# A change to a kernel

A Trainium2 kernel in Tile. Each change is traced through the code before it is run; then its result is given, and at the end why.

## The inputs

From the reference program:

~~~python
D_MODEL = 1024
BATCH = 1
SEQ = 512
DEPTH = 2
HEAD_DIM = 64
N_Q_HEADS = 8
N_KV_HEADS = 2
GQA_GROUP = N_Q_HEADS // N_KV_HEADS
WINDOW = 128
ROPE_THETA = 10000.0
RET_HEADS = 4
RET_QK_DIM = 128
RET_V_DIM = 2 * RET_QK_DIM
RET_CHUNK = 128
RET_THETA = 10000.0
D_FF = 4 * D_MODEL
EPS = 1e-6
ATT_Q = N_Q_HEADS * HEAD_DIM
ATT_KV = N_KV_HEADS * HEAD_DIM
RET_QK = RET_HEADS * RET_QK_DIM
RET_V = RET_HEADS * RET_V_DIM
SPLIT_SIZES = (ATT_Q, ATT_KV, ATT_KV, RET_QK, RET_QK, RET_V, RET_V, D_MODEL, D_MODEL)
W_IN = sum(SPLIT_SIZES)
SPLIT_POINTS = tuple(int(v) for v in np.cumsum(SPLIT_SIZES)[:-1])
GRID_W = 64
CTX_LEN = 256
D_MIX = D_MODEL
D_MLSTM = D_MIX // 2
D_NA = D_MIX - D_MLSTM
H_MLSTM = D_MLSTM // HEAD_DIM
H_NA = D_NA // HEAD_DIM
N_GATE = 4 * H_MLSTM
D_IN = 4 * D_MLSTM + 3 * D_NA + N_GATE
MLSTM_CHUNK = 64
NA_ROWS_MAX = 8
NA_COLS = 16
D_FF_2 = 4 * D_MODEL
N_MOD = 6
ROPE_BASE = 10000.0
F_BIAS_LO = 3.0
F_BIAS_HI = 6.0
_drawn_inputs = setup_inputs
def setup_inputs(seed=0):
    out = dict(first_inputs(seed))
    for name, value in second_inputs(seed + 1).items():
        if name != "x":
            out[name + "_2"] = value
    return out
def setup_inputs(seed=0):
    import zlib
    import numpy as np
    out = dict(_drawn_inputs(seed))
    spreads = {}
    factors = {'sinks': 6.938,
     'norm1_g_2': 5.777,
     'mlstm_norm_g_2': 8.0,
     'rpb_2': 8.0,
     'norm2_g_2': 4.381,
     'final_g_2': 2.844}
    for name, (base, spread) in spreads.items():
        noise = np.random.default_rng([zlib.crc32(name.encode()), seed]).standard_normal(out[name].shape)
        drawn = base * np.exp(spread * noise) if base else spread * noise
        out[name] = jnp.asarray(drawn.astype(out[name].dtype))
    for name, factor in factors.items():
        out[name] = (out[name] * factor).astype(out[name].dtype)
    return out
~~~

## The kernel

This version passes the check below. Parts that the changes do not touch are left out, as marked.

~~~python
import itertools
import numpy as np
import concourse.bass as bass
from concourse import mybir
F32 = mybir.dt.float32
F32R = mybir.dt.float32r
AF = mybir.ActivationFunctionType
ALU = mybir.AluOpType
AX = mybir.AxisListType
PSUM = bass.MemoryType.PSUM
NEG = -1.0e30
EPS = 1e-6
T = 512
D = 1024
KT = 8
NU = 53
FF = 4096
Z_IN = 6912
def host_constants():
    c = {}
    c["c_id"] = np.eye(128, dtype=np.float32)
    pos = np.arange(T, dtype=np.float64)
# ... lines 23 to 30 left out
    ret = np.stack([np.cos(ang), np.sin(ang) * sgn[:, None]], 1)
    c["c_rot"] = np.concatenate([rope, ret], 1).astype(np.float32)
    q = np.arange(128)[:, None]
    k = np.arange(256)[None]
    rel = q + 128 - k
    c["c_band"] = np.where((rel >= 0) & (rel < 128), 0.0, NEG).astype(np.float32)
    lg = np.log(1.0 - 2.0 ** (-5.0 - np.arange(4)))
    j = np.arange(128)[:, None]
    i = np.arange(T)[None]
    d = np.where(i >= j, np.exp(lg[:, None, None] * np.maximum(i - j, 0)[None]), 0.0)
    c["c_dec"] = np.ascontiguousarray((d * 128.0 ** -0.5).transpose(1, 0, 2)).astype(np.float32)
    tok = np.arange(T)
    invf = 10000.0 ** (-np.arange(16) / 16.0)
    ang = np.concatenate([invf[:, None] * (tok // 64)[None], invf[:, None] * (tok % 64)[None]], 0)
    ang = ang[p % 32]
    sgn = np.where((p % 64) < 32, -1.0, 1.0)
    c["c_axial"] = np.stack([np.cos(ang), np.sin(ang) * sgn[:, None]], 1).astype(np.float32)
    s = np.arange(128)[:, None]
    t = np.arange(128)[None]
    c["c_tri"] = np.stack([np.where(t >= s, 0.0, NEG), np.where(t <= s, 0.0, NEG)], 1).astype(np.float32)
    rst = np.ones((64, T))
    rst[:32, 0::128] = 0.0
    rst[32:, 127::128] = 0.0
    c["c_rst"] = rst.astype(np.float32)
    sel = np.zeros((64, 8, 128))
    for pr in range(4):
        for d in range(2):
            for m in range(128):
                sel[32 * d + 2 * pr + m // 64, 2 * pr + d, m] = 1.0
    c["c_sel"] = sel.astype(np.float32)
    qc = (np.arange(128) % 16)[:, None]
    def win(lo, kc):
        return np.where((kc >= lo) & (kc <= lo + 15), 0.0, NEG)
    def patch(c0, w):
        return np.tile(np.arange(c0, c0 + w), 8)[None]
    first = np.maximum(qc, 8)
    last = np.minimum(qc, 8)
    c["c_win"] = np.concatenate([win(first, patch(16, 16)), win(first, patch(8, 8)),
                                 win(qc, patch(0, 16)), win(qc, patch(16, 16)),
                                 win(last, patch(0, 16)), win(last, patch(16, 8))], 1).astype(np.float32)
    return c
def lay_out(a):
    r = np.pad(np.asarray(a), ((0, 0), (0, 0), (0, 0), (8, 8)))
    return np.ascontiguousarray(r[:, :, ::-1, ::-1])
def woven(main, nmain, side, nside):
    j = 0
    for i, _ in enumerate(main):
        while side is not None and j * nmain < (i + 1) * nside:
            j += 1
            if next(side, StopIteration) is StopIteration:
                side = None
        yield
    if side is not None:
        yield from side
def weave(main, nmain, side, nside):
    run(woven(main, nmain, side, nside))
def run(*gens):
    for g in gens:
        for _ in g:
            pass
def staged(n, *stages):
    for i in range(n + len(stages) - 1):
        for d in reversed(range(len(stages))):
            if 0 <= i - d < n:
                stages[d](i - d)
        yield
def chain(*gens):
    for g in gens:
        yield from g
class Net:
    def __init__(self, tc, A, out):
        self.tc = tc
        self.nc = tc.nc
        self.A = A
        self.out = out
        self.n = 0
        self.marks = None
    def mark(self, label):
        if self.marks is not None:
            self.marks.append((self.nc.next_id(), label))
    def nm(self, base):
        self.n += 1
        return f"{base}_{self.n}"
    def pool(self, name, bufs=1, space=None):
        if space is None:
            return self.tc.tile_pool(name=name, bufs=bufs)
        return self.tc.tile_pool(name=name, bufs=bufs, space=space)
    def t(self, pool, shape, dt=F32, tag=None, bufs=None):
        tag = tag or self.nm("t")
        kw = {} if bufs is None else {"bufs": bufs}
        return pool.tile(shape, dt, name=self.nm(tag), tag=tag, **kw)
    def u(self, n=T, dt=F32):
        return self.t(self.up, [128, T], dt, "u")[:, :n]
    def ps(self, tag):
        return self.t(self.pp[tag], [128, 512], F32, tag)
    def packed(self, n):
        while True:
            if n == T:
                yield self.u()
            else:
                two = self.u()
                yield two[:, 0:n]
                yield two[:, n : 2 * n]
    def pair(self, n):
        if n == T:
            return self.u(T, F32R), self.u(T, F32R)
        t = self.u(T, F32R)
        return t[:, 0:n], t[:, n : 2 * n]
    def split(self, src, n=T, into=None):
        nc = self.nc
        hi, lo = into or self.pair(n)
        nc.scalar.activation(hi, src, AF.Copy)
        nc.vector.tensor_tensor(lo, src, hi.bitcast(F32), op=ALU.subtract)
        return hi, lo
    def scaled_split(self, src, g):
        nc = self.nc
        hi, lo = self.pair(T)
        nc.scalar.activation(hi, src, AF.Copy, scale=g)
        nc.vector.scalar_tensor_tensor(lo, src, g, hi.bitcast(F32), op0=ALU.mult, op1=ALU.subtract)
        return hi, lo
    def w_load(self, ap, kt, cols):
        st = self.t(self.wp, [128, 2048], F32, "wst", 2)
        v = st[:, : kt * cols].rearrange("p (k c) -> p k c", k=kt)
        self.nc.sync.dma_start(out=v, in_=ap.rearrange("(k p) c -> p k c", p=128))
        return v
    def w_split(self, v, kt, cols):
        nc = self.nc
        hi = self.t(self.wp, [128, 1024], F32R, "whi", 3)
        lo = self.t(self.wp, [128, 1024], F32R, "wlo", 3)
        h = hi[:, : kt * cols].rearrange("p (k c) -> p k c", k=kt)
        l = lo[:, : kt * cols].rearrange("p (k c) -> p k c", k=kt)
        nc.scalar.activation(h, v, AF.Copy)
        nc.vector.tensor_tensor(l, v, h.bitcast(F32), op=ALU.subtract)
        return h, l
    def w_tiles(self, ap, kt):
        C = ap.shape[1]
        per = 2048 // (kt * 128)
        for c0 in range(0, C, per * 128):
            n = min(per * 128, C - c0)
            v = self.w_load(ap[:, c0 : c0 + n], kt, n)
            for j in range(0, n, 128):
                yield self.w_split(v[:, :, j : j + 128], kt, 128)
    def mm3(self, ps, wh, wl, xh, xl, first, last):
        mm = self.nc.tensor.matmul
        mm(out=ps, lhsT=wh, rhs=xh, start=first, stop=False)
        mm(out=ps, lhsT=wh, rhs=xl, start=False, stop=False)
        mm(out=ps, lhsT=wl, rhs=xh, start=False, stop=last)
    def gemm_t(self, w, xs, n, kt, order=None):
        wh, wl = w
        ps = self.ps("g")[:, :n]
        order = list(order or range(kt))
        for k in order:
            self.mm3(ps, wh[:, k], wl[:, k], xs[k][0], xs[k][1], k == order[0], k == order[-1])
        return ps
    def products(self, ap, xs, n, kt, sink, order=None):
        for i, w in enumerate(self.w_tiles(ap, kt)):
            sink(i, self.gemm_t(w, xs, n, kt, order))
            yield
    def tok_products(self, ap, xs, nb, evac):
        cols = ap.shape[1]
        kper = 1024 // cols
# ... lines 192 to 195 left out
        mm = self.nc.tensor.matmul
        for b in range(nb):
# ... lines 198 to 206 left out
            yield
    def sq_acc(self, acc, src, first, n=T):
        nc = self.nc
        if first:
            nc.scalar.activation(acc, src, AF.Square)
        else:
            s = self.u(n)
            nc.scalar.activation(s, src, AF.Square)
            nc.vector.tensor_tensor(acc, acc, s, op=ALU.add)
    def rstd_cols(self, col, v, n):
        nc = self.nc
        sh = list(col.shape)
        m, s, y = [self.t(self.sp, [128, 16], F32, f"rs{i}", 2)[:, : sh[1]] for i in range(3)]
        nc.vector.tensor_scalar(m, v, 1.0 / n, EPS, op0=ALU.mult, op1=ALU.add)
        nc.scalar.activation(s, m, AF.Sqrt)
        nc.vector.reciprocal(s, s)
        nc.vector.tensor_tensor(y, s, s, op=ALU.mult)
        nc.vector.tensor_tensor(y, y, m, op=ALU.mult)
        nc.vector.tensor_scalar(y, y, -0.5, 1.5, op0=ALU.mult, op1=ALU.add)
        nc.vector.tensor_tensor(col, s, y, op=ALU.mult)
    def tok_sums(self, ps, accs, nb):
        mm = self.nc.tensor.matmul
        for b in range(nb):
            for i, a in enumerate(accs):
                mm(out=ps[:, b : b + 1], lhsT=a[:, b * 128 : (b + 1) * 128], rhs=self.ones[:, 0:1],
                   start=i == 0, stop=i == len(accs) - 1)
    def bcast(self, ps, col, nb):
        for b in range(nb):
            self.nc.tensor.matmul(out=ps[:, b * 128 : (b + 1) * 128],
                                  lhsT=col[:, b : b + 1].broadcast_to([128, 128]),
                                  rhs=self.ident, start=True, stop=True)
    def rms_end(self, acc, square=False, n=T):
        nc = self.nc
        nb = n // 128
# ... lines 241 to 250 left out
        row = self.u(n)
        nc.vector.tensor_copy(row, pb[:, :n])
        return col, row
    def transposes(self, srcs, n):
        for k in range(KT):
            ps = self.ps("g")
            for b in range(n // 128):
                self.nc.tensor.transpose(ps[:, b * 128 : (b + 1) * 128],
                                         srcs[b][k // 4][:, (k % 4) * 128 : (k % 4 + 1) * 128], self.ident)
            yield k, ps[:, :n]
    def load_tokens(self, ap, n):
        srcs = []
        for b in range(n // 128):
            srcs.append([self.u(), self.u()])
            for c in range(2):
                self.nc.sync.dma_start(out=srcs[b][c], in_=ap[b * 128 : (b + 1) * 128, c * T : (c + 1) * T])
        return srcs
    def get_x(self, d, n=T):
        src = self.packed(n)
        xs = []
        for k in range(KT):
            xs.append(next(src))
            self.nc.sync.dma_start(out=xs[k], in_=d[k])
        return xs
    def put_x(self, xs, d):
        for k in range(KT):
            self.nc.sync.dma_start(out=d[k], in_=xs[k])
    def swap_dma(self, dst, src, kind):
        dma = self.nc.sync.dma_start
        if kind == 0:
            for b in range(4):
                dma(out=dst[32 * b : 32 * b + 32], in_=src[32 * (b ^ 1) : 32 * (b ^ 1) + 32])
        else:
            dma(out=dst[0:128:2], in_=src[1:128:2])
            dma(out=dst[1:128:2], in_=src[0:128:2])
    def rotate(self, ps, cos, sin, kind):
        nc = self.nc
        z, zs = self.u(), self.u()
        nc.scalar.activation(z, ps, AF.Copy)
        self.swap_dma(zs, z, kind)
        nc.vector.tensor_tensor(z, z, cos, op=ALU.mult)
        nc.gpsimd.tensor_tensor(zs, zs, sin, op=ALU.mult)
        nc.vector.tensor_tensor(z, z, zs, op=ALU.add)
        return z
    def key_pairs(self, z, p0, n):
        nc = self.nc
        h2, l2 = self.pair(n)
        src = z[p0 : p0 + 64]
        nc.scalar.activation(h2[0:64], src, AF.Copy)
        nc.scalar.activation(h2[64:128], src, AF.Copy)
        same = h2[p0 : p0 + 64].bitcast(F32)
        nc.vector.tensor_tensor(l2[0:64], src, same, op=ALU.subtract)
        nc.vector.tensor_tensor(l2[64:128], src, same, op=ALU.subtract)
        return h2, l2
    def query_stack(self, z, p0, n, perm=None):
        nc = self.nc
        qs = self.u(n, F32R)
        o = 64 - p0
        src = z[p0 : p0 + 64]
        a, b = qs[p0 : p0 + 64], qs[o : o + 64]
        if perm is not None:
            src, a, b = perm(src, False), perm(a, True), perm(b, True)
        nc.scalar.activation(a, src, AF.Copy)
        nc.vector.tensor_tensor(b, src, a.bitcast(F32), op=ALU.subtract)
        return qs
    def consts(self):
        nc, A = self.nc, self.A
        cp = self.cp
        self.ident = self.t(cp, [128, 128])
        nc.sync.dma_start(out=self.ident, in_=A["c_id"])
        self.ones = self.t(cp, [128, 1])
        nc.gpsimd.memset(self.ones, 1.0)
    def attention(self, zq, zk, av, sink8, ao):
        nc = self.nc
        V = nc.vector
        mm = nc.tensor.matmul
        keys, qs, pairs, units = {}, {}, {}, {}
        def prep(p):
            if p % 2 == 0:
                keys[p // 2] = self.key_pairs(zk, 64 * (p // 2), T)
            qs[p] = [self.query_stack(zq[p], 64 * j, T) for j in range(2)]
        def scores(i):
            p, b = divmod(i, 4)
            if i == 0:
                prep(0)
            if b == 0:
                pairs[p] = [self.t(self.bp, [128, 4, 2], F32, tag, 3) for tag in ("mx", "den")]
            if b == 2 and p < 3:
                prep(p + 1)
            kh, kl = keys[p // 2]
            nb = 1 if b == 0 else 2
            nk = 128 * nb
            k0 = (b + 1 - nb) * 128
            S = self.ps("s").rearrange("p (j k) -> p j k", j=2)
            mx, den = pairs[p][:2]
            ss = self.u().rearrange("p (j k) -> p j k", j=2)
            nm = self.t(self.bp, [128, 2], F32, "nm", 3)
            for j in range(2):
                lq = qs[p][j][:, b * 128 : (b + 1) * 128]
                mm(out=S[:, j, :nk], lhsT=lq, rhs=kh[:, k0 : k0 + nk], start=True, stop=False)
                mm(out=S[:, j, :nk], lhsT=lq, rhs=kl[:, k0 : k0 + nk], start=False, stop=True)
            for j in range(2):
                V.tensor_tensor_reduce(ss[:, j, :nk], S[:, j, :nk], self.band[:, 256 - nk :], 1.0,
                                       sink8[:, 2 * p + j : 2 * p + j + 1], ALU.add, ALU.max, mx[:, b, j : j + 1])
            V.tensor_scalar(nm, mx[:, b], -0.125, None, op0=ALU.mult)
            for j in range(2):
                nc.scalar.activation(ss[:, j, :nk], ss[:, j, :nk], AF.Exp, bias=nm[:, j : j + 1], scale=0.125,
                                     accum_out=den[:, b, j : j + 1])
            units[i] = (nb, k0, ss)
        def turn(i):
            nb, k0, ss = units[i]
            pt = self.ps("t")
            for c in range(nb):
                for j in range(2):
                    nc.tensor.transpose(pt[:, (2 * c + j) * 128 : (2 * c + j + 1) * 128],
                                        ss[:, j, c * 128 : (c + 1) * 128], self.ident)
            P = self.u()
            if i % 2 == 0:
                nc.scalar.activation(P[:, : 256 * nb], pt[:, : 256 * nb], AF.Copy)
            else:
                V.tensor_copy(P[:, : 256 * nb], pt[:, : 256 * nb])
            units[i] = (nb, k0, P)
        def values(i):
            p, b = divmod(i, 4)
            nb, k0, P = units[i]
            if b == 0:
                pairs[p].append(self.na_pair())
            po = pairs[p][2]
            g = 64 * (p // 2)
            for j in range(2):
                for c in range(nb):
                    mm(out=po[:, b, j], lhsT=P[:, (2 * c + j) * 128 : (2 * c + j + 1) * 128],
                       rhs=av[:, k0 // 128 + c, g : g + 64], start=c == 0, stop=c == nb - 1)
            if b == 3:
                mx, den, _ = pairs[p]
                V.tensor_tensor(mx, sink8[:, 2 * p : 2 * p + 2].unsqueeze(1).broadcast_to([128, 4, 2]), mx, op=ALU.subtract)
                nc.scalar.activation(mx, mx, AF.Exp, scale=0.125)
                V.tensor_tensor(den, den, mx, op=ALU.add)
                pairs[p] = self.na_norm(po, den, 4)
        def finish(i):
            if i % 4 == 3:
                self.na_finish(pairs[i // 4], 4, None, ao)
# ... lines 393 to 431 left out
    def silu_gate(self, ps, row):
        nc = self.nc
        z, s = self.u(), self.u()
        nc.vector.tensor_tensor(z, ps, row, op=ALU.mult)
        nc.scalar.activation(s, z, AF.Sigmoid)
        nc.gpsimd.tensor_tensor(z, z, s, op=ALU.mult)
        return z
    def sig_gate(self, ps, row):
        nc = self.nc
        z = self.u()
        nc.vector.tensor_tensor(z, ps, row, op=ALU.mult)
        nc.scalar.activation(z, z, AF.Sigmoid)
        return z
    def mlp(self, w1, w2, xs, n, done, parts=4):
        nc = self.nc
        F = FF // parts
        for q in range(parts):
            us = []
            def up(i, ps):
                r = self.u(n)
                nc.scalar.activation(r, ps, AF.Relu)
                nc.vector.tensor_tensor(r, r, ps, op=ALU.mult)
                us.append(self.split(r, n))
            yield from self.products(w1[:, q * F : (q + 1) * F], xs, n, KT, up)
            yield from self.products(w2[q * F : (q + 1) * F, :], us, n, F // 128, lambda m, ps: done(q, m, ps))
# ... lines 457 to 487 left out
    def final_norm(self, xs, acc, hx):
        _, row = self.rms_end(acc)
        yield
        acc = self.u()
        for k in range(KT):
            self.nc.vector.scalar_tensor_tensor(xs[k], xs[k], self.gm[:, 4, k : k + 1], row, op0=ALU.mult, op1=ALU.mult)
            self.sq_acc(acc, xs[k], k == 0)
            yield
        yield from self.modulate(xs, acc, self.mods[0], 0, 0, T, hx)
        self.put_x(xs, self.xd)
# ... lines 498 to 501 left out
        col, row = self.rms_end(acc)
# ... lines 503 to 513 left out
        def projections():
            for h in range(4):
                for o in (768, 1280):
                    yield from self.products(
                        w_in[:, o + 128 * h : o + 128 * h + 128], hs, T, KT,
                        lambda i, ps: qk.append(self.split(self.rotate(ps, rot[:, 2], rot[:, 3], 1))))
                v = self.t(self.bp, [128, 4, 256], F32, "rv", 4)
                vs.append(v)
                yield from self.tok_products(
                    w_in[:, 1792 + 256 * h : 2048 + 256 * h], hs, 4,
                    lambda b, ps: nc.scalar.activation(v[:, b], ps, AF.Copy, scale=col[:, b : b + 1]))
# ... lines 525 to 529 left out
        def ret_gates(h):
            return self.products(w_in[:, 2816 + 256 * h : 3072 + 256 * h], hs, T, KT,
                                 lambda i, ps: gates.append(self.silu_gate(ps, row)))
        def mix_gates(m):
            for o in (3840, 4864):
                yield from self.products(w_in[:, o + 128 * m : o + 128 * m + 256], hs, T, KT,
                                         lambda i, ps: sg.append(self.sig_gate(ps, row)))
        def ret(h):
            return self.retention(h, qk[2 * h], qk[2 * h + 1], vs[h], lambda: gates[2 * h : 2 * h + 2], rt)
# ... lines 539 to 543 left out
        mx = []
# ... lines 545 to 565 left out
        hs = []
        def add_mix(m, ps):
            nc.vector.tensor_tensor(xs[m], xs[m], ps, op=ALU.add)
            hs.append(self.scaled_split(xs[m], gm[:, 2 + l, m : m + 1]))
            self.sq_acc(acc, xs[m], m == 0)
        run(self.products(A["w_out"][l], mx, T, KT, add_mix))
        _, r2 = self.rms_end(acc, square=True)
# ... lines 573 to 575 left out
        def done(q, m, ps):
            t = self.u()
            nc.vector.tensor_tensor(t, ps, r2, op=ALU.mult)
            nc.vector.tensor_tensor(xs[m], xs[m], t, op=ALU.add)
            if q == 3:
                if l == 0:
                    nxt.append(self.scaled_split(xs[m], gm[:, 1, m : m + 1]))
                self.sq_acc(acc2, xs[m], m == 0)
# ... lines 584 to 590 left out
    def store_x(self, xs, dst):
        nc = self.nc
        for b in range(4):
            for c in range(2):
                o = self.u()
                ps = self.ps("g")
                for k in range(4):
                    nc.tensor.transpose(ps[:, k * 128 : (k + 1) * 128], xs[4 * c + k][:, b * 128 : (b + 1) * 128], self.ident)
                nc.vector.tensor_copy(o, ps)
                nc.sync.dma_start(out=dst[b * 128 : (b + 1) * 128, c * T : (c + 1) * T], in_=o)
    def vec_cols(self):
        nc, A = self.nc, self.A
        self.vc = self.t(self.cp, [128, 2, 128])
        rows = self.u()
# ... lines 605 to 657 left out
        _, row = self.rms_end(acc, n=n)
# ... lines 659 to 680 left out
        bias = self.t(self.bp, [128, 1], F32, "gb", 2)
# ... lines 682 to 686 left out
    def gate_rows(self, ps, bias, n, m0, res):
        nc = self.nc
        nch = n // 128
        V = nc.vector
        row = lambda: self.u(n)[0:64]
# ... lines 692 to 698 left out
        nc.scalar.activation(e, e, AF.Exp, scale=-1.0)
        s = row()
        V.tensor_scalar(s, e, 2.0, None, op0=ALU.add)
        V.reciprocal(s, s)
        V.tensor_tensor(s, s, e, op=ALU.mult)
        V.tensor_tensor(e, s, s, op=ALU.mult)
# ... lines 705 to 709 left out
        V.scalar_tensor_tensor(p, p, 1.0, s, op0=ALU.add, op1=ALU.mult)
        V.tensor_scalar(fz, fz, 0.0, None, op0=ALU.min)
# ... lines 712 to 721 left out
        V.tensor_tensor_scan(m[fw], fz[fw], ig[fw], i_fw, op0=ALU.add, op1=ALU.max)
        V.tensor_tensor_scan(m[bw, ::-1], fz[bw, ::-1], ig[bw, ::-1], i_bw, op0=ALU.add, op1=ALU.max)
        V.tensor_tensor_scan(b[fw], rst[fw], fz[fw], 0.0, op0=ALU.mult, op1=ALU.add)
# ... lines 725 to 727 left out
        V.tensor_tensor(a, b, m, op=ALU.subtract)
# ... lines 729 to 745 left out
        V.tensor_tensor(g(tmp), g(a), mb(0), op=ALU.add)
# ... lines 747 to 763 left out
    def gate_cols(self, rows, n):
        nc = self.nc
        V = nc.vector
# ... lines 767 to 785 left out
    def mlstm_states(self, km, vaug, gates, C, n, st):
        nc = self.nc
        V = nc.vector
# ... lines 789 to 822 left out
    def mlstm_out(self, km, qm, vaug, gates, n, st, so, ys):
        nc = self.nc
        V = nc.vector
        dr, cols, _, _ = gates
# ... lines 827 to 830 left out
        def weights(i):
# ... lines 832 to 843 left out
            W = Ws[i] = self.u(n)
# ... lines 845 to 849 left out
        def scores(i):
            p, j, d = i // 4, i // 2 % 2, i % 2
            p0 = 64 * j
            if d == 0:
                S = Ss[i] = self.ps("s")
                for c in range(nch):
                    cs = slice(128 * c, 128 * c + 128)
                    nc.tensor.matmul(out=S[:, cs], lhsT=km[p][p0 : p0 + 64, cs], rhs=qm[p][p0 : p0 + 64, cs], start=True, stop=True)
            V.scalar_tensor_tensor(Ws[i], Ss[i - d][:, :n], 0.125, Ws[i], op0=ALU.mult, op1=ALU.mult)
        def outs(i):
            p, j, d = i // 4, i // 2 % 2, i % 2
            h, p0 = 2 * p + j, 64 * j
            W = Ws.pop(i)
# ... lines 863 to 874 left out
            H = Hs[p].rearrange("p (c j e) -> p c j e", j=2, e=64)
# ... lines 876 to 882 left out
            if i % 4 == 3:
                self.head_norm(Hs[p], p, so, n)
        def turn(i):
            if i % 4 != 3:
                return
            ps = self.ps("t")
            for c in range(nch):
                nc.tensor.transpose(ps[:, 128 * c : 128 * c + 128], Hs[i // 4][:, 128 * c : 128 * c + 128], self.ident)
            ys.append(self.split(ps[:, :n], n))
        return staged(16, weights, lambda i: None, scores, outs, lambda i: None, turn)
    def head_norm(self, H, p, so, n):
        nc = self.nc
        V = nc.vector
# ... lines 896 to 900 left out
        V.tensor_reduce(mu, hv, axis=AX.X, op=ALU.add)
        V.tensor_scalar(mu, mu, -1.0 / 64, None, op0=ALU.mult)
        V.tensor_tensor(hv, hv, wide(mu), op=ALU.add)
# ... lines 904 to 906 left out
        for c in range(nch):
            cs = slice(128 * c, 128 * c + 128)
            nc.gpsimd.tensor_tensor(H[:, cs], H[:, cs], so[c][:, 128 * p : 128 * p + 128], op=ALU.mult)
        self.rstd_cols(rs, var, 64)
        V.tensor_tensor(hv, hv, wide(rs), op=ALU.mult)
    def out_gate(self, w, hs, n, l, so):
        nc = self.nc
        mg = self.u()
        nc.sync.dma_start(out=mg, in_=self.A["mlstm_norm_g_2"][l].unsqueeze(0).broadcast_to([128, T]))
        so += [self.u() for _ in range(n // 128)]
        for c0 in range(0, T, 256):
            yield from self.tok_products(
                w[:, 1536 + c0 : 1792 + c0], hs, n // 128,
                lambda b, ps: nc.scalar.activation(so[b][:, c0 : c0 + 256], ps, AF.Sigmoid))
        for b in range(n // 128):
            nc.gpsimd.tensor_tensor(so[b], so[b], mg, op=ALU.mult)
    def proj(self, w, hs, n, res, scale=1.0):
        src = self.packed(n)
        def sink(i, ps):
            res.append(next(src))
            self.nc.scalar.activation(res[-1], ps, AF.Copy, scale=scale)
        return self.products(w, hs, n, KT, sink)
    def v_aug(self, w, hs, n, st):
        nc = self.nc
        nch = n // 128
        va = st["va"] = self.t(self.bp, [128, 4, 8, 65], F32, "va", 1)[:, :nch]
        nc.gpsimd.memset(va[:, :, :, 64:65], 1.0)
        for c0 in range(0, T, 256):
            yield from self.tok_products(
                w[:, c0 : c0 + 256], hs, nch,
                lambda b, ps: nc.scalar.activation(va[:, b, c0 // 64 : c0 // 64 + 4, 0:64],
                                                   ps.rearrange("p (h e) -> p h e", e=64), AF.Copy))
    def na_pair(self, tag="o"):
        return self.ps(tag).rearrange("p (b j e) -> p b j e", j=2, e=64)
    def na_norm(self, po, den, nb):
        V = self.nc.vector
        V.reciprocal(den[:, 0:nb], den[:, 0:nb])
        ot = self.u(128 * nb)
        V.tensor_tensor(ot.rearrange("p (b e) -> p b e", e=64), po[:, 0:nb].rearrange("p b j e -> p (b j) e"),
                        den[:, 0:nb].rearrange("p b j -> p (b j)").unsqueeze(2).broadcast_to([128, 2 * nb, 64]), op=ALU.mult)
        return ot
    def na_finish(self, ot, nb, perm, ys):
        nc = self.nc
        n = 128 * nb
        pt = self.ps("t")
        for b in range(nb):
            nc.tensor.transpose(pt[:, 128 * b : 128 * b + 128], ot[:, 128 * b : 128 * b + 128], self.ident)
        hi, lo = self.pair(n)
        src = pt[:, :n]
        a, b_, s = (hi, lo, src) if perm is None else (perm(hi, False), perm(lo, False), perm(src, True))
        nc.scalar.activation(a, s, AF.Copy)
        nc.vector.tensor_tensor(b_, s, a.bitcast(F32), op=ALU.subtract)
        ys.append((hi, lo))
    def na_ctx(self, zq, zk, vc, ys):
        nc = self.nc
        mm = nc.tensor.matmul
        heads, pairs, units = {}, {}, {}
        def prep(h):
            heads[h] = (self.key_pairs(zk[h // 2], 64 * (h % 2), 256), self.query_stack(zq[h // 2], 64 * (h % 2), 256))
        def scores(i):
            h, b = divmod(i, 2)
            if i == 0:
                prep(0)
            if b == 0 and h < 7:
                prep(h + 1)
            if i % 4 == 0:
                pairs[h // 2] = [self.t(self.bp, [128, 4, 2], F32, "nden", 3)]
            (kh, kl), qs = heads[h]
            S = self.ps("s")[:, 0:256]
            lq = qs[:, 128 * b : 128 * b + 128]
            mm(out=S, lhsT=lq, rhs=kh, start=True, stop=False)
            mm(out=S, lhsT=lq, rhs=kl, start=False, stop=True)
            mx = self.t(self.bp, [128, 2], F32, "nmx", 3)[:, 0:1]
            nc.vector.tensor_reduce(mx, S, axis=AX.X, op=ALU.max)
            nc.vector.tensor_scalar(mx, mx, -1.0, None, op0=ALU.mult)
            P = units[i] = self.u(256)
            nc.scalar.activation(P, S, AF.Exp, bias=mx, accum_out=pairs[h // 2][0][:, b, h % 2 : h % 2 + 1])
        def turn(i):
            P = units[i]
            pt = self.ps("t")
            for c in range(2):
                nc.tensor.transpose(pt[:, 128 * c : 128 * c + 128], P[:, 128 * c : 128 * c + 128], self.ident)
            PT = units[i] = self.u(256)
            nc.vector.tensor_copy(PT, pt[:, 0:256])
        def values(i):
            h, b = divmod(i, 2)
            p, j = h // 2, h % 2
            PT = units.pop(i)
            if i % 4 == 0:
                pairs[p].append(self.na_pair())
            den, po = pairs[p]
            for c in range(2):
                mm(out=po[:, b, j], lhsT=PT[:, 128 * c : 128 * c + 128], rhs=vc[c][:, 64 * h : 64 * h + 64],
                   start=c == 0, stop=c == 1)
            if i % 4 == 3:
                pairs[p] = self.na_norm(po, den, 2)
        def finish(i):
            if i % 4 == 3:
                self.na_finish(pairs[i // 4], 2, None, ys)
        return staged(16, scores, turn, values, finish)
    def bias_table(self, l, h):
        nc = self.nc
        raw = self.t(self.bp, [128, 8, 32], F32, "braw", 2)
        rp = self.A["rpb_pad"]
        for qr in range(8):
            off = rp[l, h, qr, 0:1].offset
            src = bass.AP(rp.tensor, off, [[1, 16], [47, 8], [1, 32]])
            nc.sync.dma_start(out=raw[16 * qr : 16 * qr + 16], in_=src)
        tb = self.t(self.bp, [128, 640], F32, "btab", 2)
        rv = raw[:, ::-1, ::-1]
        o = 0
        for c0, w in ((16, 16), (8, 8), (0, 16), (16, 16), (0, 16), (16, 8)):
            d = lambda ap: ap[:, o : o + 8 * w].rearrange("p (r c) -> p r c", r=8)
            nc.gpsimd.tensor_tensor(d(tb), rv[:, :, c0 : c0 + w], d(self.win), op=ALU.add)
            o += 8 * w
        return tb
    def na_x(self, l, zq, zk, V, zkc, vc, ys):
        nc = self.nc
        mm = nc.tensor.matmul
        grid = lambda ap: ap.rearrange("p (r c) -> p r c", c=64)
        def perm(ap, out):
            if out:
                return ap.rearrange("p (b r c) -> p r b c", b=4, r=8)
            return ap.rearrange("p (r b c) -> p r b c", r=8, b=4)
        blocks = [(0, [(0, 8, 16), (3, 0, 8)]), (192, [(0, 8, 16), (1, 24, 16)]),
                  (192, [(1, 24, 16), (2, 40, 16)]), (448, [(2, 40, 16), (3, 56, 8)])]
        heads, pairs, units = {}, {}, {}
        def prep(h):
            p, p0 = h // 2, 64 * (h % 2)
            heads[h] = (self.key_pairs(zk[p], p0, T), self.key_pairs(zkc[p], p0, 256),
                        self.query_stack(zq[p], p0, T, perm), self.bias_table(l, h))
        def scores(i):
            h, b = divmod(i, 4)
            o, pieces = blocks[b]
            if i == 0:
                prep(0)
            if b == 1 and h < 7:
                prep(h + 1)
            if i % 8 == 0:
                pairs[h // 2] = [self.t(self.bp, [128, 4, 2], F32, "nden", 3)]
            (kh, kl), (ch, cl), qs, tb = heads[h]
            S = self.ps("s")
            lq = qs[:, 128 * b : 128 * b + 128]
            mm(out=S[:, 0:256], lhsT=lq, rhs=ch, start=True, stop=False)
            mm(out=S[:, 0:256], lhsT=lq, rhs=cl, start=False, stop=True)
            mx = self.t(self.bp, [128, 2], F32, "nmx", 3)
            nc.vector.tensor_reduce(mx[:, 0:1], S[:, 0:256], axis=AX.X, op=ALU.max)
            c1 = 256 + 8 * sum(w for _, _, w in pieces)
            if c1 == 512:
                c0 = pieces[0][1]
                view = lambda ap: grid(ap)[:, :, c0 : c0 + 32].rearrange("p r (j c) -> p j r c", j=2)
                mm(out=S[:, 256:512], lhsT=lq, rhs=view(kh), start=True, stop=False)
                mm(out=S[:, 256:512], lhsT=lq, rhs=view(kl), start=False, stop=True)
            else:
                q0 = 256
                for (_, c0, w) in pieces:
                    out = S[:, q0 : q0 + 8 * w]
                    mm(out=out, lhsT=lq, rhs=grid(kh)[:, :, c0 : c0 + w], start=True, stop=False)
                    mm(out=out, lhsT=lq, rhs=grid(kl)[:, :, c0 : c0 + w], start=False, stop=True)
                    q0 += 8 * w
            nc.vector.tensor_tensor_reduce(S[:, 256:c1], S[:, 256:c1], tb[:, o : o + c1 - 256], 1.0, mx[:, 0:1],
                                           ALU.add, ALU.max, mx[:, 1:2])
            nc.vector.tensor_scalar(mx[:, 1:2], mx[:, 1:2], -1.0, None, op0=ALU.mult)
            P = units[i] = self.u()
            nc.scalar.activation(P[:, :c1], S[:, :c1], AF.Exp, bias=mx[:, 1:2], accum_out=pairs[h // 2][0][:, b, h % 2 : h % 2 + 1])
        def rows(b):
            return (slice(0, 64), slice(0, 128), slice(0, 128), slice(64, 128))[b]
        def turn(i):
            b = i % 4
            P = units[i]
            ks = rows(b)
            pt = self.ps("t")
            for c in range(3):
                nc.tensor.transpose(pt[:, 128 * c : 128 * c + 128], P[:, 128 * c : 128 * c + 128], self.ident)
            PT = units[i] = self.u()
            if b in (1, 2):
                nc.tensor.transpose(pt[:, 384:512], P[:, 384:512], self.ident)
            else:
                mm(out=pt[ks, 384:512], lhsT=P[:, 384:448], rhs=self.ident, start=True, stop=True)
            nc.scalar.activation(PT[:, 0:192], pt[:, 0:192], AF.Copy)
            nc.vector.tensor_copy(PT[:, 192:384], pt[:, 192:384])
            nc.vector.tensor_copy(PT[ks, 384:512], pt[ks, 384:512])
        def values(i):
            h, b = divmod(i, 4)
            p = h // 2
            PT = units.pop(i)
            if i % 8 == 0:
                pairs[p].append(self.na_pair())
            den, po = pairs[p]
            out = po[:, b, h % 2]
            hs = slice(64 * h, 64 * h + 64)
            ks = rows(b)
            (v0, _, _), (v1, _, _) = blocks[b][1]
            mm(out=out, lhsT=PT[:, 0:128], rhs=vc[0][:, hs], start=True, stop=False)
            mm(out=out, lhsT=PT[:, 128:256], rhs=vc[1][:, hs], start=False, stop=False)
            mm(out=out, lhsT=PT[:, 256:384], rhs=V[v0][:, hs], start=False, stop=False)
            mm(out=out, lhsT=PT[ks, 384:512], rhs=V[v1][ks, hs], start=False, stop=True)
            if i % 8 == 7:
                pairs[p] = self.na_norm(po, den, 4)
        def finish(i):
            if i % 8 == 7:
                self.na_finish(pairs[i // 8], 4, perm, ys)
        return staged(32, scores, turn, values, finish)
    def na_values(self, w, hs, V):
        nc = self.nc
        zs = []
        def sink(i, ps):
            z = self.u()
            g = ps.rearrange("p (r c) -> p r c", c=64)
            nc.scalar.activation(z[:, 0:384].rearrange("p (b r c) -> p r b c", b=3, r=8),
                                 g[:, :, 8:56].rearrange("p r (b c) -> p r b c", c=16), AF.Copy)
            nc.vector.tensor_copy(z[:, 384:448].rearrange("p (r c) -> p r c", r=8), g[:, :, 0:8])
            nc.vector.tensor_copy(z[:, 448:512].rearrange("p (r c) -> p r c", r=8), g[:, :, 56:64])
            zs.append(z)
        yield from self.products(w, hs, T, KT, sink)
        for b in range(4):
            ps = self.ps("t")
            for i in range(4):
                nc.tensor.transpose(ps[:, 128 * i : 128 * i + 128], zs[i][:, 128 * b : 128 * b + 128], self.ident)
            V.append(self.u())
            nc.scalar.activation(V[b], ps, AF.Copy)
    def tok_values(self, w, hs, v):
        nc = self.nc
        v += [self.u() for _ in range(2)]
        for c0 in range(0, T, 256):
            yield from self.tok_products(w[:, c0 : c0 + 256], hs, 2,
                                         lambda b, ps: nc.scalar.activation(v[b][:, c0 : c0 + 256], ps, AF.Copy))
    def na_proj(self, l, hs, n, s, need_out=True):
        w = self.A["w_in_2"][l]
        s["k"], s["v"], s["q"] = [], [], []
        yield from self.proj(w[:, 2560:3072], hs, n, s["k"])
        if n == T:
            yield from self.na_values(w[:, 3072:3584], hs, s["v"])
        else:
            yield from self.tok_values(w[:, 3072:3584], hs, s["v"])
        if need_out:
            yield from self.proj(w[:, 2048:2560], hs, n, s["q"], 0.125)
    def ml_proj(self, l, hs, n, s, m0, need_out=True):
        nc, A = self.nc, self.A
        w = A["w_in_2"][l]
        gw, bias = self.gate_weights(w, l)
        ps = self.gemm_t(gw, hs, n, KT)
        rows = []
        gates = self.gate_rows(ps, bias, n, m0, rows)
        next(gates)
        yield
        if n == T:
            rope = [self.u(), self.u()]
            for i in range(2):
                nc.sync.dma_start(out=rope[i], in_=A["c_axial"][:, i])
        for nm, c0 in (("km", 512), ("qm", 0)):
            s[nm] = []
            if nm == "qm" and not need_out:
                continue
            if n == T:
                g = self.products(w[:, c0 : c0 + 512], hs, n, KT,
                                  lambda i, ps: s[nm].append(self.rotate(ps, rope[0], rope[1], 0)))
            else:
                g = self.proj(w[:, c0 : c0 + 512], hs, n, s[nm])
            if nm == "km":
                yield from woven(chain(g, self.v_aug(w[:, 1024:1536], hs, n, s)), 3, gates, 3)
                s["gates"] = self.gate_cols(rows, n)
            else:
                yield from g
    def ml_run(self, s, n, st, so=None, ys=None):
        m0C = st.get("C")
        yield from self.mlstm_states(s["km"], s["va"], s["gates"], m0C, n, st)
        if ys is not None:
            yield from self.mlstm_out(s["km"], s["qm"], s["va"], s["gates"], n, st, so, ys)
    def mix_out(self, l, xs, ys, mod, c, n):
        V = self.nc.vector
        acc = self.u(n)
        def add(m, ps):
            V.scalar_tensor_tensor(xs[m], ps, mod[:, 16 + m, c : c + 1], xs[m], op0=ALU.mult, op1=ALU.add)
            self.sq_acc(acc, xs[m], m == 0, n)
        return acc, self.products(self.A["w_out_2"][l], ys, n, KT, add, [4, 5, 6, 7, 0, 1, 2, 3])
    def mlp2(self, l, xs, hs, mod, c, n, acc, parts):
        V = self.nc.vector
        def done(q, m, ps):
            V.scalar_tensor_tensor(xs[m], ps, mod[:, 40 + m, c : c + 1], xs[m], op0=ALU.mult, op1=ALU.add)
            if q == parts - 1:
                self.sq_acc(acc, xs[m], m == 0, n)
        return self.mlp(self.A["w_mlp1_2"][l], self.A["w_mlp2_2"][l], hs, n, done, parts)
    def ctx_start(self):
        nc = self.nc
        self.cacc = self.u(256)
        src = self.packed(256)
        xc = []
        for k, ps in self.transposes(self.load_tokens(self.A["ctx_2"][0], 256), 256):
            xc.append(next(src))
            nc.vector.tensor_copy(xc[k], ps)
            self.sq_acc(self.cacc, xc[k], k == 0, 256)
        yield
        self.put_x(xc, self.cd)
        self.hc = []
        yield from self.modulate(xc, self.cacc, self.mods[0], 0, 1, 256, self.hc)
    def second_block(self, xs, acc):
        C = 256
        with self.pool("b2") as self.bp:
            self.tri = self.const_load("c_tri", [128, 2, 128])
            self.win = self.const_load("c_win", [128, 640])
            mods = self.mods
            hc = self.hc
            sc, stc, sx = {}, {}, {}
            ym, yn, so = [], [], []
            w = self.A["w_in_2"]
            self.mark("ctxna0")
            hx = []
            weave(self.na_proj(0, hc, C, sc), 12, self.final_norm(xs, acc, hx), 18)
            weave(chain(self.ml_proj(0, hc, C, sc, None), self.out_gate(w[0], hc, C, 0, so)), 17,
                  self.na_ctx(sc["q"], sc["k"], sc["v"], yn), 19)
            self.mark("xna0")
            weave(self.na_proj(0, hx, T, sx), 12, self.ml_run(sc, C, stc, so, ym), 25)
            xc = self.get_x(self.cd, C)
            cacc, g = self.mix_out(0, xc, ym + yn, mods[0], 1, C)
            run(g)
            self.mark("xnab0")
            ym, yn, so = [], [], []
            weave(chain(self.ml_proj(0, hx, T, sx, stc["m"]), self.out_gate(w[0], hx, T, 0, so)), 25,
                  self.na_x(0, sx["q"], sx["k"], sx["v"], sc["k"], sc["v"], yn), 35)
            self.mark("xml0")
            hc = []
# ... lines 1229 to 1242 left out
            hx = []
            weave(chain(self.na_proj(1, hc, C, sc, False), self.ml_proj(1, hc, C, sc, None, False)), 8,
                  self.modulate(xs, xacc, mods[1], 0, 0, T, hx), 9)
            self.put_x(xs, self.xd)
# ... lines 1247 to 1261 left out
            for k in range(KT):
                self.nc.vector.scalar_tensor_tensor(xs[k], xs[k], self.vc[:, 1, 16 + k : 17 + k], row,
                                                    op0=ALU.mult, op1=ALU.mult)
            self.store_x(xs, self.out[0])
    def mix_in(self, l, ys):
        xs = self.get_x(self.xd)
        acc, g = self.mix_out(l, xs, ys, self.mods[l], 0, T)
        run(g)
        hx = []
        return xs, hx, self.modulate(xs, acc, self.mods[l], 1, 0, T, hx)
    def const_load(self, nm, sh):
        t = self.t(self.bp, sh)
        self.nc.sync.dma_start(out=t, in_=self.A[nm])
        return t
    def build(self):
        P = self.pool
        with P("cc") as self.cp, P("ww") as self.wp, P("hh") as self.hp, P("ss") as self.sp, P("uu", NU) as self.up, \
                P("dd", 1, bass.MemoryType.DRAM) as self.dp, \
                P("pg", 3, PSUM) as pg, P("ps", 2, PSUM) as ps, P("pt", 2, PSUM) as pt, P("po", 1, PSUM) as po:
            self.pp = {"g": pg, "s": ps, "t": pt, "o": po}
            self.xd = [self.t(self.dp, [128, T]) for _ in range(KT)]
            self.cd = [self.t(self.dp, [128, 256]) for _ in range(KT)]
            self.second_block(*self.first_block())
def kernel(**inputs):
# ... lines 1286 to 1290 left out
    given.update(host_constants())
    nc = _bacc.Bacc("TRN2", target_bir_lowering=False, num_devices=1)
    arrays, aps = {}, {}
    for name, a in given.items():
        arrays[f"in_{name}"] = a
        aps[name] = nc.dram_tensor(f"in_{name}", a.shape, mybir.dt.from_np(a.dtype), kind="ExternalInput").ap()
    out = nc.dram_tensor("out_0", (1, T, D), F32, kind="ExternalOutput").ap()
# ... lines 1298 to 1302 left out
~~~

## The check

Each version is built for the chip and then run in the instruction-level simulator with its race detector on. The run must end, and the outputs must be finite and agree with the reference within bounds. A version can fail by a data race, a semaphore race, a deadlock, NaN or inf, wrong values, a read of memory that it has not written, or a refusal by the build. The simulator fills memory that was never written with NaN and refuses most reads of bytes that still belong to an earlier tile. Tile gives a tile its slot at its first write; tiles of one tag take their slots in the order in which the code first writes them, while other ready work may be reordered; a deadlock over slots is found when the kernel is built. The race detector takes semaphore waits and drains, with what follows from them, as order. Queue order serves between TensorE's matmuls and transposes, except in the row-tile case below; on another engine it does not order a compute instruction's write after an earlier compute instruction's read, whatever the distance. It also counts as data races, when nothing orders them, two engines on one PSUM bank and 32-partition quadrant, reads included; two matmuls from different row tiles of one tiling mode into one bank and quadrant; and two Pool instructions in which different Q7 cores both read or both write the same 16 partitions, the cores being counted from each operand's start partition. A wait on an engine's compute instruction covers its earlier compute instructions. Most reads of SBUF or PSUM bytes last written under another tensor's name are refused, padding included.

## Change 1, to the kernel above

~~~diff
--- before.py
+++ after.py
@@ -65,9 +65,10 @@
         return np.tile(np.arange(c0, c0 + w), 8)[None]
     first = np.maximum(qc, 8)
     last = np.minimum(qc, 8)
-    c["c_win"] = np.concatenate([win(first, patch(16, 16)), win(first, patch(8, 8)),
+    none = np.full((128, 64), NEG)
+    c["c_win"] = np.concatenate([win(first, patch(16, 16)), win(first, patch(8, 8)), none,
                                  win(qc, patch(0, 16)), win(qc, patch(16, 16)),
-                                 win(last, patch(0, 16)), win(last, patch(16, 8))], 1).astype(np.float32)
+                                 win(last, patch(0, 16)), none, win(last, patch(16, 8))], 1).astype(np.float32)
     return c
 def lay_out(a):
     r = np.pad(np.asarray(a), ((0, 0), (0, 0), (0, 0), (8, 8)))
@@ -1012,10 +1013,10 @@
             off = rp[l, h, qr, 0:1].offset
             src = bass.AP(rp.tensor, off, [[1, 16], [47, 8], [1, 32]])
             nc.sync.dma_start(out=raw[16 * qr : 16 * qr + 16], in_=src)
-        tb = self.t(self.bp, [128, 640], F32, "btab", 2)
+        tb = self.t(self.bp, [128, 768], F32, "btab", 2)
         rv = raw[:, ::-1, ::-1]
         o = 0
-        for c0, w in ((16, 16), (8, 8), (0, 16), (16, 16), (0, 16), (16, 8)):
+        for c0, w in ((16, 16), (8, 8), (8, 8), (0, 16), (16, 16), (0, 16), (8, 8), (16, 8)):
             d = lambda ap: ap[:, o : o + 8 * w].rearrange("p (r c) -> p r c", r=8)
             nc.gpsimd.tensor_tensor(d(tb), rv[:, :, c0 : c0 + w], d(self.win), op=ALU.add)
             o += 8 * w
@@ -1028,8 +1029,13 @@
             if out:
                 return ap.rearrange("p (b r c) -> p r b c", b=4, r=8)
             return ap.rearrange("p (r b c) -> p r b c", r=8, b=4)
-        blocks = [(0, [(0, 8, 16), (3, 0, 8)]), (192, [(0, 8, 16), (1, 24, 16)]),
-                  (192, [(1, 24, 16), (2, 40, 16)]), (448, [(2, 40, 16), (3, 56, 8)])]
+        def patch(ap, v0, v1):
+            ap = grid(ap)
+            if v1 < 3:
+                return [(256, ap[:, :, 16 * v0 + 8 : 16 * v0 + 40].rearrange("p r (j c) -> p j r c", j=2))]
+            outer = bass.AP(ap.tensor, ap.offset, [ap.ap[0], [56, 2], [64, 8], [1, 8]])
+            return [(128, ap[:, :, 16 * v0 + 8 : 16 * v0 + 24]), (128, outer)]
+        blocks = [(0, 0, 3), (256, 0, 1), (256, 1, 2), (512, 2, 3)]
         heads, pairs, units = {}, {}, {}
         def prep(h):
             p, p0 = h // 2, 64 * (h % 2)
@@ -1037,7 +1043,7 @@
                         self.query_stack(zq[p], p0, T, perm), self.bias_table(l, h))
         def scores(i):
             h, b = divmod(i, 4)
-            o, pieces = blocks[b]
+            o, v0, v1 = blocks[b]
             if i == 0:
                 prep(0)
             if b == 1 and h < 7:
@@ -1051,41 +1057,24 @@
             mm(out=S[:, 0:256], lhsT=lq, rhs=cl, start=False, stop=True)
             mx = self.t(self.bp, [128, 2], F32, "nmx", 3)
             nc.vector.tensor_reduce(mx[:, 0:1], S[:, 0:256], axis=AX.X, op=ALU.max)
-            c1 = 256 + 8 * sum(w for _, _, w in pieces)
-            if c1 == 512:
-                c0 = pieces[0][1]
-                view = lambda ap: grid(ap)[:, :, c0 : c0 + 32].rearrange("p r (j c) -> p j r c", j=2)
-                mm(out=S[:, 256:512], lhsT=lq, rhs=view(kh), start=True, stop=False)
-                mm(out=S[:, 256:512], lhsT=lq, rhs=view(kl), start=False, stop=True)
-            else:
-                q0 = 256
-                for (_, c0, w) in pieces:
-                    out = S[:, q0 : q0 + 8 * w]
-                    mm(out=out, lhsT=lq, rhs=grid(kh)[:, :, c0 : c0 + w], start=True, stop=False)
-                    mm(out=out, lhsT=lq, rhs=grid(kl)[:, :, c0 : c0 + w], start=False, stop=True)
-                    q0 += 8 * w
-            nc.vector.tensor_tensor_reduce(S[:, 256:c1], S[:, 256:c1], tb[:, o : o + c1 - 256], 1.0, mx[:, 0:1],
+            c = 256
+            for (n, hi), (_, lo) in zip(patch(kh, v0, v1), patch(kl, v0, v1)):
+                mm(out=S[:, c : c + n], lhsT=lq, rhs=hi, start=True, stop=False)
+                mm(out=S[:, c : c + n], lhsT=lq, rhs=lo, start=False, stop=True)
+                c += n
+            nc.vector.tensor_tensor_reduce(S[:, 256:512], S[:, 256:512], tb[:, o : o + 256], 1.0, mx[:, 0:1],
                                            ALU.add, ALU.max, mx[:, 1:2])
             nc.vector.tensor_scalar(mx[:, 1:2], mx[:, 1:2], -1.0, None, op0=ALU.mult)
             P = units[i] = self.u()
-            nc.scalar.activation(P[:, :c1], S[:, :c1], AF.Exp, bias=mx[:, 1:2], accum_out=pairs[h // 2][0][:, b, h % 2 : h % 2 + 1])
-        def rows(b):
-            return (slice(0, 64), slice(0, 128), slice(0, 128), slice(64, 128))[b]
+            nc.scalar.activation(P, S, AF.Exp, bias=mx[:, 1:2], accum_out=pairs[h // 2][0][:, b, h % 2 : h % 2 + 1])
         def turn(i):
-            b = i % 4
             P = units[i]
-            ks = rows(b)
             pt = self.ps("t")
-            for c in range(3):
+            for c in range(4):
                 nc.tensor.transpose(pt[:, 128 * c : 128 * c + 128], P[:, 128 * c : 128 * c + 128], self.ident)
             PT = units[i] = self.u()
-            if b in (1, 2):
-                nc.tensor.transpose(pt[:, 384:512], P[:, 384:512], self.ident)
-            else:
-                mm(out=pt[ks, 384:512], lhsT=P[:, 384:448], rhs=self.ident, start=True, stop=True)
-            nc.scalar.activation(PT[:, 0:192], pt[:, 0:192], AF.Copy)
-            nc.vector.tensor_copy(PT[:, 192:384], pt[:, 192:384])
-            nc.vector.tensor_copy(PT[ks, 384:512], pt[ks, 384:512])
+            nc.scalar.activation(PT[:, 0:224], pt[:, 0:224], AF.Copy)
+            nc.vector.tensor_copy(PT[:, 224:512], pt[:, 224:512])
         def values(i):
             h, b = divmod(i, 4)
             p = h // 2
@@ -1095,18 +1084,15 @@
             den, po = pairs[p]
             out = po[:, b, h % 2]
             hs = slice(64 * h, 64 * h + 64)
-            ks = rows(b)
-            (v0, _, _), (v1, _, _) = blocks[b][1]
-            mm(out=out, lhsT=PT[:, 0:128], rhs=vc[0][:, hs], start=True, stop=False)
-            mm(out=out, lhsT=PT[:, 128:256], rhs=vc[1][:, hs], start=False, stop=False)
-            mm(out=out, lhsT=PT[:, 256:384], rhs=V[v0][:, hs], start=False, stop=False)
-            mm(out=out, lhsT=PT[ks, 384:512], rhs=V[v1][ks, hs], start=False, stop=True)
+            _, v0, v1 = blocks[b]
+            for c, v in enumerate((vc[0], vc[1], V[v0], V[v1])):
+                mm(out=out, lhsT=PT[:, 128 * c : 128 * c + 128], rhs=v[:, hs], start=c == 0, stop=c == 3)
             if i % 8 == 7:
                 pairs[p] = self.na_norm(po, den, 4)
         def finish(i):
             if i % 8 == 7:
                 self.na_finish(pairs[i // 8], 4, perm, ys)
-        return staged(32, scores, turn, values, finish)
+        return staged(32, scores, lambda i: None, turn, lambda i: None, values, lambda i: None, finish)
     def na_values(self, w, hs, V):
         nc = self.nc
         zs = []
@@ -1204,7 +1190,7 @@
         C = 256
         with self.pool("b2") as self.bp:
             self.tri = self.const_load("c_tri", [128, 2, 128])
-            self.win = self.const_load("c_win", [128, 640])
+            self.win = self.const_load("c_win", [128, 768])
             mods = self.mods
             hc = self.hc
             sc, stc, sx = {}, {}, {}
~~~

### Trace

1. Hunks in order.
- `c_win` grows from 640 to 768 columns, with two all-`NEG` 64-column blocks at 192:256 and 640:704.
- `bias_table`: `btab` (bufs 2, pool `bp`) becomes [128, 768], with eight pieces.
- `na_x`: new `patch` with a hand-built `outer` pattern; `blocks` become (offset, v0, v1).
- `scores`: always fills `S[:, 256:512]` (tag "s") and all of `P` (tag "u").
- `turn`: four full transposes into `pt` (tag "t"), copies split at 224; `rows` removed.
- `values`: four 128-row matmuls into `po` (tag "o").
- `staged` goes from 4 to 7 stages.
- `self.win` is loaded as [128, 768].

2. Do table and mask line up? Table widths 8·w: 128, 64, 64, 128, 128, 128, 64, 64, so offsets are 0, 128, 192, 256, 384, 512, 640, 704, ending at 768. The `c_win` pieces have the same widths. `none` sits at 192 and 640, where the filler `(8, 8)` pieces fall. `rv[:, :, 8:16]` lies inside the 32 columns loaded into `raw`. The filler is finite plus -1e30, and stays finite.

3. Keys against the table, per block.
- b=0: (0, 0, 3). Patch 1 is grid columns 8:24, as in the old `(0, 8, 16)`. `outer` gives columns 0:8 of 8 rows, then 56:64. The table at 128:192 is the old `(8, 8)` piece for columns 0:8, and 192:256 masks 56:64.
- b=1: columns 8:40, table 256:512, equal to the old 192:448.
- b=2: v0=1, columns 24:56, as the old `c0=24`.
- b=3: (512, 2, 3). Columns 40:56 meet the table at 512:640. Columns 0:8 meet `none` at 640:704, and 56:64 meet `(16, 8)` at 704:768.

All four agree with the old pieces.

4. Is `outer` legal and in bounds? Dim 0 is `ap.ap[0]`, the partition step of `kh`. The Trainium skill, SBUF — State Buffer, states that later dims step along the partition. The largest offset is 56 + 7·64 + 7 = 511, inside the 512-wide row. There are three free dims, as in the `p j r c` view. `key_pairs` writes all 128 partitions and 512 columns of `h2` and `l2`, and `ap.tensor` is the same tile, so every byte read was written under that name.

5. Keys against values. `na_values` puts grid columns 0:8 at `z[:, 384:448]` and 56:64 at `z[:, 448:512]`, both in (r, c) order. After the transpose, `V[3]` rows 0:64 and 64:128 match the order of `outer`. Masked keys give exp of about -1e30, which is 0; the maximum is seeded by `mx[:, 0:1]` from the context scores and is finite. Zero times finite `V[3]` adds nothing to `po` or `den`.

6. Written-bits in `S`. For b=0 the groups 0:256, 256:384 and 384:512 each open with `start=True` and close before the next opens. The Trainium skill, PSUM — Partial Sum Buffer, says a start clears bits and leaves data, so finished groups survive. In `po`, each group of four matmuls is contiguous in TensorE order. All now use 128 rows, which removes the 64-row tile matmuls.

7. Full-width reads. `activation(P, S, ...)` reads 512 columns, all written by the matmuls of step 6. `pt` is written whole by four transposes, and the copies 0:224 (ScalarE) and 224:512 (VectorE) cover `PT`. Both engines read one bank of one tile; Tile's overlap tracking serialises same-bank pairs of two engines within a tensor, which orders them.

8. New staging. At trip t the order is `finish(t-6)`, `values(t-4)`, `turn(t-2)`, `scores(t)`, over 38 trips. t=0: scores(0). t=2: turn(0), scores(2). t=4: values(0), turn(2), scores(4). t=37: finish(31). `units[i]` is set at i, replaced at i+2, popped at i+4. `pairs[p]` is created at trip 8p, extended at 8p+4, replaced at 8p+11 and read at 8p+13, always under its own key. `weave` with `nside` 35 stops after 35 steps; `yield from side` runs the last three, still inside the same `weave` call.

9. Small tags.
- "nden" (3): at most `pairs[p]` and `pairs[p+1]` are live.
- "nmx" (3), "s" (2), "t" (2): allocated and last read within one stage call.
- "o" (1): `po` of pair p is last read by `na_norm` at trip 8p+11; the next is first written at 8p+12. If the projections woven alongside used "o" in `tok_products` (left out), the tile was held across trips before the change too, for the same 8 trips.
- "btab" (2): head h+1 is written at scores(4h+1); head h-1 was last read at scores(4h-1).

None of these can wait on later code.

10. Tag "u", 53 slots. Extra live tiles at the peak, taken at `scores(t)` with `prep`: before, `PT(t-1)` and `P(t)`, 2 tiles. Now `PT(t-3)`, `PT(t-2)`, `P(t-1)`, `P(t)`, 4 tiles. `ot` lives two trips instead of one: written at 8p+11, read at the start of 8p+13. `prep` runs at trips 8p+9 and 8p+13, the latter after `finish`, so `ot` is not live during a `prep`.

11. Live count during the weave in layer 0. `xs` was stored by `put_x`. Early: `hx` 16, `sx` k/v/q 12, `sc` k 2 and v 2, giving 32 without `xc` and `cacc`. Heads take 4 each (`kh`, `kl`, packed context pair, `qs`), two live, 8: 40. In-flight 4: 44. Main side early: `rope` 2, gate rows, `km` up to 4, rotate temporaries 2. As trips advance, q and k tiles are released pair by pair (k and q one each, context k one per two pairs) while `ys` gains 2 per pair, and `km` 4, `qm` 4, `so` 4, `mg` 1 accumulate. Late, around trip 29: `hx` 16, V 4, `vc` 2, heads 8, in-flight 4, `ys` 4 to 6, `km`/`qm` 8, `so` and `mg` up to 5, about 51 to 53, again without `xc` and `cacc`. The gate-row tiles are in `gate_rows` and `gate_cols`, left out, so the exact peak cannot be formed. Refinement: 38 trips against `nside` 35 moves the last `prep` (trip 25) to main step 18 of 25. After trip 27 only one head is live, lowering the late figure by 4 to about 47 to 49.

12. SBUF. Growth is 512 B for `win` and 2 × 512 B for `btab`, 1.5 KiB per partition. Printed pools: "u" 106 KiB, `wst` 16, `whi`/`wlo` 24, `va` about 8.1, `btab` 6, `braw` 2, `win` 3, `tri` 1, near 167 KiB against about 208 usable. The rest is left out; the printed margin is wide.

13. Weighing. Indices, masks, written bytes and PSUM groups all close. Two risks remain possible, neither shown: a slot deadlock on "u" from two more live tiles, then lack of SBUF space. The riskiest new access is the `outer` operand reading both edge strips of `kh`; it is closed by offset 511 inside the row and by the `none` blocks at 192 and 640. The forecast is a pass.

Verdict before the run: it passes the check (chance of passing: 70 in 100).

### Result

The version passed the check.

## Why change 1 passed

A near version failed with a data race:

~~~text
PsumBankConflict: PSUM bank conflict (core 0): PE WRITE(o_3123_17075) and the earlier PE WRITE(o_3123_17075) both use PSUM bank 7, partitions 0-31, and nothing orders them: the earlier instruction is PE instruction #10210 and engine PE is only synchronized with PE instructions through #10186. PSUM collision: two Tensor Engine matmuls from different row tiles (stationary operands at SBUF partitions 64 and 0, tiling mode 64x128) write the same PSUM bank quadrant (partitions 0-127 and 0-127) without ordering. The PE array runs different row tiles of one tiling mode concurrently; on trn2 this is NRT error 1004 (PSUM_COLLISION) at 4 or more fp32 columns per matmul and silently wrong sums at 1-2 c [cut]
~~~

From that version to this one (the hunks that bear on the fault; 3 others are left out):

~~~diff
--- before.py
+++ after.py
@@ -66,7 +66,8 @@
     first = np.maximum(qc, 8)
     last = np.minimum(qc, 8)
-    c["c_win"] = np.concatenate([win(first, patch(16, 16)), win(first, patch(8, 8)),
+    none = np.full((128, 64), NEG)
+    c["c_win"] = np.concatenate([win(first, patch(16, 16)), win(first, patch(8, 8)), none,
                                  win(qc, patch(0, 16)), win(qc, patch(16, 16)),
-                                 win(last, patch(0, 16)), win(last, patch(16, 8))], 1).astype(np.float32)
+                                 win(last, patch(0, 16)), none, win(last, patch(16, 8))], 1).astype(np.float32)
     return c
 def lay_out(a):
@@ -1029,6 +1030,11 @@
                 return ap.rearrange("p (b r c) -> p r b c", b=4, r=8)
             return ap.rearrange("p (r b c) -> p r b c", r=8, b=4)
-        blocks = [(0, [(0, 8, 16), (3, 0, 8)]), (192, [(0, 8, 16), (1, 24, 16)]),
-                  (192, [(1, 24, 16), (2, 40, 16)]), (448, [(2, 40, 16), (3, 56, 8)])]
+        def patch(ap, v0, v1):
+            ap = grid(ap)
+            if v1 < 3:
+                return [(256, ap[:, :, 16 * v0 + 8 : 16 * v0 + 40].rearrange("p r (j c) -> p j r c", j=2))]
+            outer = bass.AP(ap.tensor, ap.offset, [ap.ap[0], [56, 2], [64, 8], [1, 8]])
+            return [(128, ap[:, :, 16 * v0 + 8 : 16 * v0 + 24]), (128, outer)]
+        blocks = [(0, 0, 3), (256, 0, 1), (256, 1, 2), (512, 2, 3)]
         heads, pairs, units = {}, {}, {}
         def prep(h):
@@ -1052,39 +1058,22 @@
             mx = self.t(self.bp, [128, 2], F32, "nmx", 3)
             nc.vector.tensor_reduce(mx[:, 0:1], S[:, 0:256], axis=AX.X, op=ALU.max)
-            c1 = 256 + 8 * sum(w for _, _, w in pieces)
-            if c1 == 512:
-                c0 = pieces[0][1]
-                view = lambda ap: grid(ap)[:, :, c0 : c0 + 32].rearrange("p r (j c) -> p j r c", j=2)
-                mm(out=S[:, 256:512], lhsT=lq, rhs=view(kh), start=True, stop=False)
-                mm(out=S[:, 256:512], lhsT=lq, rhs=view(kl), start=False, stop=True)
-            else:
-                q0 = 256
-                for (_, c0, w) in pieces:
-                    out = S[:, q0 : q0 + 8 * w]
-                    mm(out=out, lhsT=lq, rhs=grid(kh)[:, :, c0 : c0 + w], start=True, stop=False)
-                    mm(out=out, lhsT=lq, rhs=grid(kl)[:, :, c0 : c0 + w], start=False, stop=True)
-                    q0 += 8 * w
-            nc.vector.tensor_tensor_reduce(S[:, 256:c1], S[:, 256:c1], tb[:, o : o + c1 - 256], 1.0, mx[:, 0:1],
+            c = 256
+            for (n, hi), (_, lo) in zip(patch(kh, v0, v1), patch(kl, v0, v1)):
+                mm(out=S[:, c : c + n], lhsT=lq, rhs=hi, start=True, stop=False)
+                mm(out=S[:, c : c + n], lhsT=lq, rhs=lo, start=False, stop=True)
+                c += n
+            nc.vector.tensor_tensor_reduce(S[:, 256:512], S[:, 256:512], tb[:, o : o + 256], 1.0, mx[:, 0:1],
                                            ALU.add, ALU.max, mx[:, 1:2])
             nc.vector.tensor_scalar(mx[:, 1:2], mx[:, 1:2], -1.0, None, op0=ALU.mult)
             P = units[i] = self.u()
-            nc.scalar.activation(P[:, :c1], S[:, :c1], AF.Exp, bias=mx[:, 1:2], accum_out=pairs[h // 2][0][:, b, h % 2 : h % 2 + 1])
-        def rows(b):
-            return (slice(0, 64), slice(0, 128), slice(0, 128), slice(64, 128))[b]
+            nc.scalar.activation(P, S, AF.Exp, bias=mx[:, 1:2], accum_out=pairs[h // 2][0][:, b, h % 2 : h % 2 + 1])
         def turn(i):
-            b = i % 4
             P = units[i]
-            ks = rows(b)
             pt = self.ps("t")
-            for c in range(3):
+            for c in range(4):
                 nc.tensor.transpose(pt[:, 128 * c : 128 * c + 128], P[:, 128 * c : 128 * c + 128], self.ident)
             PT = units[i] = self.u()
-            if b in (1, 2):
-                nc.tensor.transpose(pt[:, 384:512], P[:, 384:512], self.ident)
-            else:
-                mm(out=pt[ks, 384:512], lhsT=P[:, 384:448], rhs=self.ident, start=True, stop=True)
-            nc.scalar.activation(PT[:, 0:192], pt[:, 0:192], AF.Copy)
-            nc.vector.tensor_copy(PT[:, 192:384], pt[:, 192:384])
-            nc.vector.tensor_copy(PT[ks, 384:512], pt[ks, 384:512])
+            nc.scalar.activation(PT[:, 0:224], pt[:, 0:224], AF.Copy)
+            nc.vector.tensor_copy(PT[:, 224:512], pt[:, 224:512])
         def values(i):
             h, b = divmod(i, 4)
@@ -1096,10 +1085,7 @@
             out = po[:, b, h % 2]
             hs = slice(64 * h, 64 * h + 64)
-            ks = rows(b)
-            (v0, _, _), (v1, _, _) = blocks[b][1]
-            mm(out=out, lhsT=PT[:, 0:128], rhs=vc[0][:, hs], start=True, stop=False)
-            mm(out=out, lhsT=PT[ks, 384:512], rhs=V[v1][ks, hs], start=False, stop=False)
-            mm(out=out, lhsT=PT[:, 128:256], rhs=vc[1][:, hs], start=False, stop=False)
-            mm(out=out, lhsT=PT[:, 256:384], rhs=V[v0][:, hs], start=False, stop=True)
+            _, v0, v1 = blocks[b]
+            for c, v in enumerate((vc[0], vc[1], V[v0], V[v1])):
+                mm(out=out, lhsT=PT[:, 128 * c : 128 * c + 128], rhs=v[:, hs], start=c == 0, stop=c == 3)
             if i % 8 == 7:
                 pairs[p] = self.na_norm(po, den, 4)
~~~

The riskiest place is `values`, where `pairs[p].append(self.na_pair())` takes the single "o" bank as `po` and both heads and all four blocks of a pair write into it.

In the near version `mm(out=out, lhsT=PT[ks, 384:512], rhs=V[v1][ks, hs], ...)` uses 64 rows: `slice(64, 128)` for b=3 and `slice(0, 64)` for b=0. The message names stationary operands at partitions 64 and 0 in mode 64x128, in bank 7 of an `o` tile. That is likely `values` for b=3 of head 2p followed by b=0 of head 2p+1.

The rule comes from the message and from the Trainium skill, PSUM — Partial Sum Buffer: different row tiles may not write one bank at once, so queue order does not separate them.

The original kernel held these matmuls too. With four stages, `turn(i+1)` was issued after `values(i)`, so `values(i+1)`'s wait on the `PT` copies likely covered it. The seven-stage `staged` call issues `turn(i+1)` a trip before `values(i)`, which removes that cover.

This version runs `lhsT=PT[:, 128 * c : 128 * c + 128]` for all four pieces, so only full 128-row matmuls remain. The `none` blocks at 192 and 640 zero the extra 64 keys. Behaviour on the chip is not run.

The trace in hindsight. Step 6 decided it: "All now use 128 rows". It did not note that the longer staging likely made this necessary. Steps 3 to 5 closed the masks and `outer`.

Step 9's "for the same 8 trips" holds as a length: `po` is held for 8 trips both times, and the window moved from 8p+2..8p+9 to 8p+4..8p+11. Step 11 is false in "moves the last `prep`": `scores` is the first stage in both versions and `nside` stays 35, so trip 25 falls at main step 18 before and after the change. Its "After trip 27 only one head is live" holds, since head 6's last `scores` runs at trip 27, but the totals there were estimates.

Steps 11 and 12 rested on left-out lines. The pass settles the "u" slot and SBUF doubts.

To carry over. When a change spreads pipeline stages further apart, check whether matmuls from different 64-row tiles into one PSUM bank had been ordered only by a cross-engine wait that the new order moves. Full 128-row operands with masked padding remove such a pair.
